# A change to a kernel

A Trainium2 kernel in Tile. Each change is traced through the code before it is run; then its result is given, and at the end why.

## The inputs

From the reference program:

~~~python
D_MODEL = 1024
BATCH = 1
SEQ = 512
DEPTH = 1
CHUNK = 64
Q_BLOCK = 128
HEAD_DIM = 64
N_HEADS_SB = 8
N_HEADS_FOX = 8
D_SB = N_HEADS_SB * HEAD_DIM
D_FOX = N_HEADS_FOX * HEAD_DIM
N_BRANCH = 2
IN_SIZES = (D_SB, D_SB, D_SB, D_SB,
            D_FOX, D_FOX, D_FOX, D_FOX,
            N_HEADS_FOX,
            N_BRANCH * D_MODEL)
D_IN = sum(IN_SIZES)
EPS = 1e-6
NEG_BIG = -1e30
N_MEM = 256
MIX_WIDTH = D_MODEL
DA_WIDTH = MIX_WIDTH // 2
CV_WIDTH = MIX_WIDTH - DA_WIDTH
DA_HEADS = 4
DA_VDIM = DA_WIDTH // DA_HEADS
DA_QKDIM = DA_VDIM // 2
ROT_DIM = DA_QKDIM // 4
ROPE_THETA = 500000.0
CV_KERNEL = 31
X_HEADS = 4
X_HEAD_DIM = D_MODEL // X_HEADS
D_FF = 2816
FFN_KERNEL = 3
Q_COLS = DA_HEADS * 2 * DA_QKDIM
K_COLS = DA_HEADS * 2 * DA_QKDIM
V_COLS = DA_HEADS * DA_VDIM
CV_COLS = 2 * CV_WIDTH
IN_COLS = Q_COLS + K_COLS + V_COLS + CV_COLS
_drawn_inputs = setup_inputs
def setup_inputs(seed=0):
    out = dict(first_inputs(seed))
    for name, value in second_inputs(seed + 1).items():
        if name != "x":
            out[name + "_2"] = value
    return out
def setup_inputs(seed=0):
    import zlib
    import numpy as np
    out = dict(_drawn_inputs(seed))
    spreads = {}
    factors = {'norm_g': 5.564,
     'b_gate': 8.0,
     'norm_mix_g_2': 3.1,
     'lam_q1_2': 8.0,
     'lam_k1_2': 2.839,
     'subln_g_2': 5.929,
     'cv_dw_b_2': 3.525,
     'cv_ln_g_2': 6.006,
     'cv_ln_b_2': 6.723,
     'norm_cross_g_2': 8.0,
     'norm_mem_g_2': 8.0,
     'norm_ffn_g_2': 3.988,
     'norm_final_g_2': 2.855}
    for name, (base, spread) in spreads.items():
        noise = np.random.default_rng([zlib.crc32(name.encode()), seed]).standard_normal(out[name].shape)
        drawn = base * np.exp(spread * noise) if base else spread * noise
        out[name] = __import__('jax').numpy.asarray(drawn.astype(out[name].dtype))
    for name, factor in factors.items():
        out[name] = (out[name] * factor).astype(out[name].dtype)
    return out
~~~

## The kernel

This version passes the check below. Parts that the changes do not touch are left out, as marked.

~~~python
from contextlib import ExitStack
import concourse.bass as bass
import concourse.tile as tile
from concourse import mybir
from concourse._compat import with_exitstack
F32 = mybir.dt.float32
F32R = mybir.dt.float32r
BF16 = mybir.dt.bfloat16
I32 = mybir.dt.int32
AF = mybir.ActivationFunctionType
ALU = mybir.AluOpType
AX = mybir.AxisListType
PSUM = bass.MemoryType.PSUM
DRAM = bass.MemoryType.DRAM
P = 128
T = 512
NT = 4
D = 1024
KD = 8
NM = 256
NF = 22
EPS = 1e-6
NEG = -1e30
LAM_INIT = 0.2
PI = 3.1415925
C2PI = (6.28125, 0.0019350051879882812, 3.019813448190689e-07)
UNITS = {}
N_UNITS = 0
def _add(name, n):
    global N_UNITS
    UNITS[name] = N_UNITS
    N_UNITS += n
for _name, _n in (
    ("mk", 8), ("mv", 8), ("ada", 24), ("va", 4), ("za", 4), ("zb", 4), ("qa", 4), ("ka", 4),
    ("wf", 1), ("vb", 4), ("qb", 4), ("kb", 4), ("g", 16), ("osb", 4), ("ofox", 4), ("wout", 8),
    ("u2", 8), ("v2", 4), ("q2", 4), ("k2", 4), ("wo2a", 4), ("wo2c", 4), ("cq", 8), ("co", 8),
    ("up", 44), ("down", 24),
):
    _add(_name, _n)
VEC = {}
N_VEC = 0
def _vadd(name, n):
    global N_VEC
    VEC[name] = (N_VEC, n)
    N_VEC += n
for _name, _n in (
    ("c", 8), ("b_shift", 8), ("b_scale", 8), ("b_mgate", 8), ("norm_g", 8), ("b_gate", 16),
    ("final_g", 8), ("g_mix", 8), ("g_cross", 8), ("g_mem", 8), ("g_ffn", 8), ("g_final", 8),
    ("subln", 1), ("cv_b", 4), ("ln_g", 4), ("ln_b", 4), ("cv_w", 4 * 31), ("ffn_w", 44 * 3),
    ("b_forget", 1), ("m_hi", 1), ("m_lo", 1),
):
    _vadd(_name, _n)
CST = {"ident": (0, 128), "freq": (128, 8), "msb": (136, 128), "mfox": (264, 128), "sel": (392, 256)}
N_CST = 648
START_LO = "P"
B1_LO = "DP"
B2_LO = "P"
DENSE_LO = "DP"
FFN_LO = "DP"
CONV_POOL = 7
@with_exitstack
def block_kernel(ctx, tc, wts, vec, lam_v, cst, x_t, mem_t, pos, out):
    nc = tc.nc
    pe, act, dve, pool = nc.tensor, nc.scalar, nc.vector, nc.gpsimd
    def f32(ap):
        return ap.bitcast(F32)
    const = ctx.enter_context(tc.tile_pool(name="const", bufs=1))
    wrp = ctx.enter_context(tc.tile_pool(name="wr", bufs=3))
    whp = ctx.enter_context(tc.tile_pool(name="wh", bufs=3))
    wlp = ctx.enter_context(tc.tile_pool(name="wl", bufs=3))
    hp = ctx.enter_context(tc.tile_pool(name="h", bufs=24))
    smp = ctx.enter_context(tc.tile_pool(name="small", bufs=2))
    dramp = ctx.enter_context(tc.tile_pool(name="dram", bufs=1, space=DRAM))
    ps = ctx.enter_context(tc.tile_pool(name="ps", bufs=1, space=PSUM))
    def ps_lin(n=T):
        return ps.tile([P, n], F32, tag="lin", bufs=3, name="lin")
    def ps_z():
        return ps.tile([P, T], F32, tag="z", bufs=3, name="z")
    def ps_pv():
        return ps.tile([P, T], F32, tag="pv", bufs=1, name="pv")
    def ps_sm():
        return ps.tile([P, T], F32, tag="sm", bufs=1, name="sm")
    def htile(dt=F32R):
        return hp.tile([P, T], dt, tag="h", name="h")
    def mm(o, lhsT, rhs, start, stop):
        pe.matmul(o, lhsT=lhsT, rhs=rhs, start=start, stop=stop, skip_group_check=True)
    def load(i, n=D):
        raw = wrp.tile([P, D], F32, tag="wr", name="wr")
        nc.sync.dma_start(out=raw[:, :n], in_=wts[i, :, :n])
        return raw
    lo_on = {"D": dve, "P": pool}
    lo_seq = ["D", 0]
    def lo_engine():
        lo_seq[1] += 1
        return lo_on[lo_seq[0][lo_seq[1] % len(lo_seq[0])]]
    def split(raw, n=D):
        hi = whp.tile([P, D], F32R, tag="wh", name="wh")
        lo = wlp.tile([P, D], F32R, tag="wl", name="wl")
        act.copy(out=hi[:, :n], in_=raw[:, :n])
        lo_engine().tensor_tensor(out=lo[:, :n], in0=raw[:, :n], in1=f32(hi[:, :n]), op=ALU.subtract)
        return hi, lo
    def unit(name, j, n=D):
        return split(load(UNITS[name] + j, n), n)
    def mm3(o, wh, wl, xh, xl, start, stop):
        mm(o, wh, xh, start, False)
        mm(o, wh, xl, False, False)
        mm(o, wl, xh, False, stop)
    def lin_k(o, w, off, xs, start=True, stop=True):
        wh, wl = w
        n = len(xs)
        for j, (xh, xl) in enumerate(xs):
            c = slice(off + j * P, off + (j + 1) * P)
            mm3(o, wh[:, c], wl[:, c], xh, xl, start and j == 0, stop and j == n - 1)
    def chunk(name, c, xs):
        o = ps_lin()
        lin_k(o, unit(name, c), 0, xs)
        return o
    def tok(name, xs, half):
        banks = [ps_lin(), ps_lin()]
        for kk in range(2):
            wh, wl = unit(name, 2 * half + kk)
            for j in range(4):
                k = 4 * kk + j
                xh, xl = xs[k]
                c = slice(j * 256, (j + 1) * 256)
                for i in range(NT):
                    o = banks[i // 2][:, (i % 2) * 256:(i % 2) * 256 + 256]
                    t = slice(i * P, (i + 1) * P)
                    mm(o, xh[:, t], wh[:, c], k == 0 and i % 2 == 0, False)
                    mm(o, xh[:, t], wl[:, c], False, False)
                    mm(o, xl[:, t], wh[:, c], False, k == 7)
        return banks
    def split_sb(src, hi=None, lo=None):
        hi = htile() if hi is None else hi
        lo = htile() if lo is None else lo
        act.copy(out=hi, in_=src)
        dve.tensor_tensor(out=lo, in0=src, in1=f32(hi), op=ALU.subtract)
        return hi, lo
    def scaled_split(src, g):
        hi, lo = htile(), htile()
        act.activation(out=hi, in_=src, func=AF.Identity, scale=g)
        dve.scalar_tensor_tensor(out=lo, in0=src, scalar=g, in1=f32(hi), op0=ALU.mult, op1=ALU.subtract)
        return hi, lo
    vecs = const.tile([P, N_VEC], F32, name="vecs")
    idf = const.tile([P, P + 8], F32, name="idf")
    start = ExitStack()
    st = start.enter_context(tc.tile_pool(name="start", bufs=1))
    memt = st.tile([P, KD, NM], F32, name="memt")
    xt0 = st.tile([P, KD, T], F32, name="xt0")
    csts = st.tile([P, N_CST], F32, name="csts")
# ... lines 151 to 155 left out
    def V(name, j=0, n=1):
        o = VEC[name][0] + j
        return vecs[:, o:o + n]
    def C(name):
        o, n = CST[name]
        return csts[:, o:o + n]
    ones = const.tile([P, P], F32, name="ones")
    dve.memset(ones, 1.0)
    ident = idf[:, :P]
    freq = idf[:, P:]
    identb = const.tile([P, P], BF16, name="identb")
    msb = const.tile([P, P], BF16, name="msb")
    mfox = const.tile([P, P], BF16, name="mfox")
    def col_sums(accs):
        o = ps_sm()
        for a, acc in enumerate(accs):
            for i in range(NT):
                pe.matmul(o[:, a * NT + i:a * NT + i + 1], lhsT=acc[:, i * P:(i + 1) * P],
                          rhs=ones[:, 0:1], start=True, stop=True)
        return o[:, :len(accs) * NT]
    def rsq_v(o, v):
        w = o.shape[1]
        y, t, g = (smp.tile([P, 16], F32, tag="rq" + n, name="rq")[:, :w] for n in "ytg")
        dve.tensor_scalar(out=y.bitcast(I32), in0=v.bitcast(I32), scalar1=1, scalar2=None,
                          op0=ALU.arith_shift_right)
        dve.tensor_scalar(out=y.bitcast(I32), in0=y.bitcast(I32), scalar1=-1, scalar2=0x5F3759DF,
                          op0=ALU.mult, op1=ALU.add)
        dve.tensor_scalar(out=g, in0=v, scalar1=-0.5, scalar2=None, op0=ALU.mult)
        for n in range(3):
            dve.tensor_tensor(out=t, in0=y, in1=y, op=ALU.mult)
            dve.tensor_tensor(out=t, in0=t, in1=g, op=ALU.mult)
            dve.scalar_tensor_tensor(out=o if n == 2 else y, in0=t, scalar=1.5, in1=y, op0=ALU.add, op1=ALU.mult)
    def rsq(o, src, n):
        v = smp.tile([P, 16], F32, tag="rv", name="rv")[:, :o.shape[1]]
        dve.tensor_scalar(out=v, in0=src, scalar1=1.0 / n, scalar2=EPS, op0=ALU.mult, op1=ALU.add)
        rsq_v(o, v)
    def bcast(col, o, nt=NT):
        dg = smp.tile([P, NT, P], F32, tag="dg", bufs=1, name="dg")
        for i in range(nt):
            dve.tensor_scalar(out=dg[:, i], in0=ident, scalar1=col[:, i:i + 1], scalar2=None, op0=ALU.mult)
        b = ps_sm()
        pe.matmul(b[:, :nt * P], lhsT=ones, rhs=dg[:, :nt].rearrange("p a b -> p (a b)"), start=True, stop=True)
        act.copy(out=o, in_=b[:, :nt * P])
    def add_squares(acc, src, first, scale=1.0):
        if first:
            act.activation(out=acc, in_=src, func=AF.Square, scale=scale)
        else:
            q = smp.tile([P, T], F32, tag="sq", name="sq")
            act.activation(out=q, in_=src, func=AF.Square, scale=scale)
            pool.tensor_tensor(out=acc, in0=acc, in1=q, op=ALU.add)
    msum = ps_sm()
    for k in range(KD):
        q = st.tile([P, NM], F32, tag="msq", bufs=2, name="msq")
        act.activation(out=q, in_=memt[:, k], func=AF.Square)
        for i in range(2):
            mm(msum[:, i:i + 1], q[:, i * P:(i + 1) * P], ones[:, 0:1], k == 0 and i == 0, k == KD - 1)
    mrc = st.tile([P, 2], F32, name="mrc")
    rsq(mrc, msum[:, :2], D)
    mrb = st.tile([P, NM], F32, name="mrb")
    bcast(mrc, mrb, 2)
    mh = st.tile([P, KD, NM], F32R, name="mh")
    ml = st.tile([P, KD, NM], F32R, name="ml")
    for k in range(KD):
        g = V("g_mem", k)
        act.activation(out=mh[:, k], in_=memt[:, k], func=AF.Identity, scale=g)
        dve.scalar_tensor_tensor(out=ml[:, k], in0=memt[:, k], scalar=g, in1=f32(mh[:, k]),
                                 op0=ALU.mult, op1=ALU.subtract)
    acc3 = st.tile([P, 3, D], F32, name="acc3")
    def ada_k(part, k):
        raw = st.tile([P, D], F32, tag="ar", bufs=3, name="ar")
        nc.sync.dma_start(out=raw, in_=wts[UNITS["ada"] + part * KD + k])
        if k == 0:
            dve.tensor_scalar(out=acc3[:, part], in0=raw, scalar1=V("c", 0), scalar2=None, op0=ALU.mult)
        else:
            dve.scalar_tensor_tensor(out=acc3[:, part], in0=raw, scalar=V("c", k), in1=acc3[:, part],
                                     op0=ALU.mult, op1=ALU.add)
    def ada_end(part):
        o = ps_sm()
        for j in range(KD):
            pe.matmul(o[:, j:j + 1], lhsT=acc3[:, part, j * P:(j + 1) * P], rhs=ones[:, 0:1], start=True, stop=True)
        return o[:, :KD]
    shift = const.tile([P, KD], F32, name="shift")
    gain = const.tile([P, KD], F32, name="gain")
    mgate = const.tile([P, KD], F32, name="mgate")
    kv_d = dramp.tile([4, P, D], F32, name="kv_d")
    ma_d = dramp.tile([KD, P, T], F32, name="ma_d")
    kts = st.tile([P, KD, NM], F32, name="kts")
    vts = st.tile([P, 2, D], F32, name="vts")
    ms = [(mh[:, k], ml[:, k]) for k in range(KD)]
    def mem_k(c):
        o = ps_lin()
        lin_k(o[:, :NM], unit("mk", c), 0, ms)
        dve.tensor_tensor(out=kts[:, c], in0=o[:, :NM], in1=mrb, op=ALU.mult)
    def mem_v(h):
        o = ps_lin()
        for kk in range(2):
            wh, wl = unit("mv", 2 * h + kk)
            for j in range(4):
                k = 4 * kk + j
                c = slice(j * 256, (j + 1) * 256)
                for i in range(2):
                    oo = o[:, i * 256:(i + 1) * 256]
                    t = slice(i * P, (i + 1) * P)
                    mm(oo, mh[:, k, t], wh[:, c], k == 0 and i == 0, False)
                    mm(oo, mh[:, k, t], wl[:, c], False, False)
                    mm(oo, ml[:, k, t], wh[:, c], False, k == 7)
# ... lines 262 to 265 left out
    xacc = st.tile([P, T], F32, name="xacc")
    xrc = st.tile([P, NT], F32, name="xrc")
    xrb = st.tile([P, T], F32, name="xrb")
    def x_in():
        for k in range(0, KD, 2):
            nc.sync.dma_start(out=xt0[:, k:k + 2], in_=x_t[k * P:(k + 2) * P].rearrange("(k p) t -> p k t", p=P))
        nc.sync.dma_start(out=csts, in_=cst)
        for k in range(KD):
            add_squares(xacc, xt0[:, k], k == 0)
        rsq(xrc, col_sums([xacc]), D)
        bcast(xrc, xrb)
        for k in range(KD):
            pool.tensor_tensor(out=xt0[:, k], in0=xt0[:, k], in1=xrb, op=ALU.mult)
# ... lines 279 to 293 left out
    for k in range(KD):
        xk = xt0[:, k]
        dve.tensor_scalar(out=xk, in0=xk, scalar1=gain[:, k:k + 1], scalar2=shift[:, k:k + 1],
                          op0=ALU.mult, op1=ALU.add)
        hs.append(split_sb(xk))
    dve.tensor_copy(out=identb, in_=ident)
    dve.tensor_copy(out=msb, in_=C("msb"))
    dve.tensor_copy(out=mfox, in_=C("mfox"))
    for i in range(2):
        nc.sync.dma_start(out=kv_d[i], in_=kts[:, 4 * i:4 * i + 4].rearrange("p a b -> p (a b)"))
# ... lines 304 to 307 left out
    dve.tensor_tensor(out=mgate, in0=o, in1=V("b_mgate", 0, KD), op=ALU.add)
    lamv = st.tile([P, 256], F32, name="lamv")
    nc.sync.dma_start(out=lamv, in_=lam_v)
    lamt = st.tile([P, 2, 64], F32, name="lamt")
    lams = st.tile([P, 2], F32, name="lams")
    lv = lamv.rearrange("p (a b d) -> p a b d", a=2, b=2)
    dve.tensor_tensor(out=lamt, in0=lv[:, :, 0], in1=lv[:, :, 1], op=ALU.mult)
    dve.tensor_reduce(out=lams, in_=lamt, axis=AX.X, op=ALU.add)
    act.activation(out=lams, in_=lams, func=AF.Exp)
    lam = const.tile([P, 1], F32, name="lam")
    dve.tensor_tensor(out=lam, in0=lams[:, 0:1], in1=lams[:, 1:2], op=ALU.subtract)
    dve.tensor_scalar(out=lam, in0=lam, scalar1=LAM_INIT, scalar2=None, op0=ALU.add)
    start.close()
    ROWS = (((0, 0),), ((1, 0), (3, 384)), ((2, 0),))
    BW = (512, 512, 256)
    COLS = (((3, 0),), ((2, 0), (0, 384)), ((1, 0),))
    def qk_tiles(ap, n=10):
        return [ap.tile([P, T], F32R, tag="qk", bufs=n, name="qk") for _ in range(5)]
    E, O = slice(0, 64), slice(64, 128)
    def q_stack(o, scale, qe, qo):
        act.activation(out=qe[E], in_=o[E], func=AF.Copy, scale=scale)
        act.activation(out=qo[O], in_=o[O], func=AF.Copy, scale=scale)
        dve.scalar_tensor_tensor(out=qe[O], in0=o[E], scalar=scale, in1=f32(qe[E]), op0=ALU.mult, op1=ALU.subtract)
        dve.scalar_tensor_tensor(out=qo[E], in0=o[O], scalar=scale, in1=f32(qo[O]), op0=ALU.mult, op1=ALU.subtract)
    def k_stack(o, ke, ko, kl):
        act.copy(out=ke[E], in_=o[E])
        act.copy(out=ko[O], in_=o[O])
        nc.sync.dma_start(out=f32(ke[O]), in_=f32(ke[E]))
        nc.sync.dma_start(out=f32(ko[E]), in_=f32(ko[O]))
        dve.tensor_tensor(out=kl[E], in0=o[E], in1=f32(ke[E]), op=ALU.subtract)
        dve.tensor_tensor(out=kl[O], in0=o[O], in1=f32(ko[O]), op=ALU.subtract)
    def row_scores(zz, i, odd, qkt, mask, first, extra=None):
        qe, qo, ke, ko, kl = qkt
        q, k, r = (qo, ko, O) if odd else (qe, ke, E)
        t = slice(i * P, (i + 1) * P)
        mm(zz, q[:, t], k[:, i * P:], first, False)
        mm(zz, q[r, t], kl[r, i * P:], False, False)
        if extra is not None:
            sel, f = extra
            mm(zz, sel, f[:, i * P:], False, False)
        mm(zz[:, :P], identb, mask, False, True)
    def transposed(pt, ap):
        out_ = {}
        where = {i: (b, o) for b, parts in enumerate(ROWS) for i, o in parts}
        for b, parts in enumerate(COLS):
            z = ps_z()
            for c, o in parts:
                for i in range(c + 1):
                    rb_, ro = where[i]
                    ro += (c - i) * P
                    pe.transpose(z[:, o + i * P:o + (i + 1) * P], pt[rb_][:, ro:ro + P], ident)
            hi = ap.tile([P, BW[b]], F32R, tag=f"th{b}", bufs=1, name="th")
            lo = ap.tile([P, BW[b]], F32R, tag=f"tl{b}", bufs=1, name="tl")
            split_sb(z[:, :BW[b]], hi, lo)
            for c, o in parts:
                w = (c + 1) * P
                out_[c] = (hi[:, o:o + w], lo[:, o:o + w])
        return out_
    def p_tiles(ap):
        return [ap.tile([P, BW[b]], F32, tag=f"p{b}", bufs=2, name="p") for b in range(3)]
    b1 = ExitStack()
    b1p = b1.enter_context(tc.tile_pool(name="b1", bufs=1))
    gp = b1.enter_context(tc.tile_pool(name="gp", bufs=1))
    selr = gp.tile([P, 2, P], F32R, name="selr")
    sels = gp.tile([P, 2, P], F32, name="sels")
    nc.sync.dma_start(out=sels.rearrange("p a b -> p (a b)"), in_=cst[:, CST["sel"][0]:])
    pool.tensor_scalar(out=selr, in0=sels, scalar1=1.0, scalar2=None, op0=ALU.mult)
    at_st = ExitStack()
    ap = at_st.enter_context(tc.tile_pool(name="att", bufs=1))
    def values(name):
        v = ap.tile([P, NT, 4, 4, 64], F32R, tag="v", name="v")
        for half in range(2):
            for tp, o in enumerate(tok(name, hs, half)):
                for a in range(2):
                    i = 2 * tp + a
                    src = o[:, a * 256:(a + 1) * 256].rearrange("p (j e d) -> p j e d", j=2, e=2)
                    vi = v[:, i, 2 * half:2 * half + 2]
                    act.copy(out=vi[:, :, 0:4:3], in_=src)
                    dve.tensor_tensor(out=vi[:, :, 1:3], in0=src, in1=f32(vi[:, :, 0:4:3]), op=ALU.subtract)
        return v
    def silu(name, c):
        o = chunk(name, c, hs)
        t = ap.tile([P, T], F32, tag="zs", bufs=4, name="zs")
        act.activation(out=t, in_=o, func=AF.Sigmoid)
        dve.tensor_tensor(out=t, in0=o, in1=t, op=ALU.mult)
        return t
    def qk(qn, kn, c):
        qe, qo, ke, ko, kl = qkt = qk_tiles(ap)
        q_stack(chunk(qn, c, hs), 0.125, qe, qo)
        k_stack(chunk(kn, c, hs), ke, ko, kl)
        return qkt
    def head_out(v, p, odd, tt, zs):
        pv = ps_pv()
        for c in (3, 2, 1, 0):
            w = (c + 1) * P
            vs = v[:, c, p, 2 * odd:2 * odd + 2].rearrange("p a d -> p (a d)")
            mm(pv[:, :w], vs, tt[c][0], c == 3, False)
            mm(pv[:, :w], vs, tt[c][1], False, c == 0)
        r, x = (O, E) if odd else (E, O)
        y = ap.tile([P, T], F32, tag="y", bufs=2, name="y")
        act.copy(out=y[r], in_=pv[x])
        dve.tensor_tensor(out=y[r], in0=pv[r], in1=y[r], op=ALU.add)
        pool.tensor_tensor(out=zs[r], in0=zs[r], in1=y[r], op=ALU.mult)
    def stick_head(qkt, v, p, odd, zs):
        pt = p_tiles(ap)
        for b, parts in enumerate(ROWS):
            z = ps_z()
            w = BW[b]
            for i, o in parts:
                row_scores(z[:, o:o + T - i * P], i, odd, qkt, msb, o == 0)
            om = ap.tile([P, T], F32, tag="om", bufs=2, name="om")
            act.activation(out=om[:, :w], in_=z[:, :w], func=AF.Sigmoid, scale=-1.0)
            act.activation(out=pt[b], in_=z[:, :w], func=AF.Sigmoid)
            for i, o in parts:
                e = o + T - i * P - 1
                dve.tensor_tensor_scan(out=om[:, o:e], data0=om[:, o:e], data1=om[:, o:e], initial=1.0,
                                       op0=ALU.mult, op1=ALU.bypass)
                (dve if b == 0 else pool).tensor_tensor(out=pt[b][:, o + 1:e + 1], in0=pt[b][:, o + 1:e + 1],
                                                        in1=om[:, o:e], op=ALU.mult)
        head_out(v, p, odd, transposed(pt, ap), zs)
    lo_seq[0] = B1_LO
    ya = []
# ... lines 430 to 434 left out
        zs = silu("za", p)
# ... lines 436 to 443 left out
    ft = gp.tile([P, T], F32, tag="f", bufs=3, name="ft")
    fm = gp.tile([P, T], F32, tag="f", bufs=3, name="fm")
    nF = gp.tile([P, T], F32R, name="nF")
# ... lines 447 to 454 left out
    fh = gp.tile([P, T], F32R, tag="f", bufs=3, name="fh")
# ... lines 456 to 459 left out
    def gate_chunk(c):
        o = chunk("g", c, hs)
        t = gp.tile([P, T], F32, tag="gt", bufs=8, name="gt")
        act.activation(out=t, in_=o, func=AF.Sigmoid, bias=V("b_gate", c))
        return t
    g0 = []
    def first_branch(j):
        w = unit("osb", j)
        for b in range(2):
            o = ps_lin()
            lin_k(o, w, b * 512, ya)
            c = 2 * j + b
            dve.tensor_tensor(out=g0[c], in0=o, in1=g0[c], op=ALU.mult)
            nc.sync.dma_start(out=ma_d[c], in_=g0[c])
    def fox_head(qkt, v, p, odd, zs):
        pt = p_tiles(ap)
        q32 = slice(32 * p, 32 * p + 32)
        for b, parts in enumerate(ROWS):
# ... lines 478 to 481 left out
            for i, o in parts:
                zz = z[:, o:o + T - i * P]
                pp = pt[b][:, o:o + T - i * P]
                nm = smp.tile([P, 1], F32, tag="nm", bufs=4, name="nm")
                dve.reduce_max(out=nm, in_=zz, axis=AX.X, negate=True)
                sm = smp.tile([P, 1], F32, tag="smc", bufs=4, name="smc")
# ... lines 488 to 508 left out
    xr_st = ctx.enter_context(tc.tile_pool(name="xres", bufs=1, side="right"))
    xr = xr_st.tile([P, KD, T], F32, name="xr")
# ... lines 511 to 514 left out
    for j in range(4):
        w = unit("ofox", j)
        for b in range(2):
# ... lines 518 to 520 left out
            ma = gp.tile([P, T], F32, tag="f", bufs=3, name="ma")
            nc.sync.dma_start(out=ma, in_=ma_d[c])
            dve.tensor_tensor(out=g1[c], in0=o, in1=g1[c], op=ALU.mult)
            dve.tensor_tensor(out=g1[c], in0=g1[c], in1=ma, op=ALU.add)
            merged.append(split_sb(g1[c]))
    gfm = const.tile([P, KD], F32, name="gfm")
    dve.tensor_tensor(out=gfm, in0=V("final_g", 0, KD), in1=V("g_mix", 0, KD), op=ALU.mult)
    nacc = xr_st.tile([P, 2, T], F32, name="nacc")
    us = []
    for c in range(KD):
        o = chunk("wout", c, merged)
        xc = xr[:, c]
        dve.scalar_tensor_tensor(out=xc, in0=o, scalar=mgate[:, c:c + 1], in1=xc, op0=ALU.mult, op1=ALU.add)
        us.append(scaled_split(xc, gfm[:, c:c + 1]))
        add_squares(nacc[:, 0], xc, c == 0)
        add_squares(nacc[:, 1], xc, c == 0, scale=V("final_g", c))
    b1.close()
    r1c = const.tile([P, NT], F32, name="r1c")
    r12c = const.tile([P, NT], F32, name="r12c")
    rb = xr_st.tile([P, 2, T], F32, name="rb")
    cs = col_sums([nacc[:, 0], nacc[:, 1]])
    t4 = const.tile([P, NT], F32, name="t4")
    t5 = const.tile([P, NT], F32, name="t5")
    dve.tensor_scalar(out=t4, in0=cs[:, 0:NT], scalar1=1.0 / D, scalar2=EPS, op0=ALU.mult, op1=ALU.add)
    dve.tensor_scalar(out=t5, in0=cs[:, NT:2 * NT], scalar1=1.0 / D, scalar2=None, op0=ALU.mult)
    dve.scalar_tensor_tensor(out=t5, in0=t4, scalar=EPS, in1=t5, op0=ALU.mult, op1=ALU.add)
    rsq_v(r12c, t5)
    bcast(r12c, rb[:, 0])
    rsq_v(r1c, t4)
    bcast(r1c, rb[:, 1])
    for c in range(KD):
        dve.scalar_tensor_tensor(out=xr[:, c], in0=xr[:, c], scalar=V("final_g", c), in1=rb[:, 1],
                                 op0=ALU.mult, op1=ALU.mult)
    b2 = ExitStack()
    b2p = b2.enter_context(tc.tile_pool(name="b2", bufs=1))
    lo_seq[0] = B2_LO
    PADW = T + 30
    cps = []
    for c in range(4):
        cp = b2p.tile([P, PADW], F32, tag="cp", bufs=5, name="cp")
        pool.memset(cp[:, T:], 0.0)
        oa = chunk("u2", c, us)
        ob = chunk("u2", 4 + c, us)
        sg = b2p.tile([P, T], F32, tag="cpr", bufs=2, name="sg")
        dve.tensor_tensor(out=cp[:, :T], in0=oa, in1=rb[:, 0], op=ALU.mult)
        dve.tensor_tensor(out=sg, in0=ob, in1=rb[:, 0], op=ALU.mult)
        act.activation(out=sg, in_=sg, func=AF.Sigmoid)
        pool.tensor_tensor(out=cp[:, :T], in0=cp[:, :T], in1=sg, op=ALU.mult)
        cps.append(cp)
    posi = b2p.tile([P, NT], I32, name="posi")
    nc.sync.dma_start(out=posi, in_=pos)
    posf = b2p.tile([P, NT], F32, name="posf")
    dve.tensor_copy(out=posf, in_=posi)
    ang = b2p.tile([P, NT, 8], F32, name="ang")
    rk = b2p.tile([P, NT, 8], F32, name="rk")
    rkh = b2p.tile([P, NT, 8], F32, name="rkh")
    cosb = b2p.tile([P, NT, 8], F32, name="cosb")
    sinb = b2p.tile([P, NT, 8], F32, name="sinb")
    for i in range(NT):
        dve.tensor_scalar(out=ang[:, i], in0=freq, scalar1=posf[:, i:i + 1], scalar2=None, op0=ALU.mult)
    MAGIC = 12582912.0
    def ts(o, i, a, op):
        dve.tensor_scalar(out=o, in0=i, scalar1=a, scalar2=None, op0=op)
    ts(rk, ang, 0.15915494309189535, ALU.mult)
    ts(rk, rk, MAGIC, ALU.add)
    ts(rk, rk, -MAGIC, ALU.add)
    ts(rkh, rk, MAGIC * 2048.0, ALU.add)
    ts(rkh, rkh, -MAGIC * 2048.0, ALU.add)
    dve.tensor_tensor(out=rk, in0=rk, in1=rkh, op=ALU.subtract)
    for cc in C2PI:
        for kk in (rkh, rk):
# ... lines 592 to 597 left out
    sg8 = b2p.tile([P, 1], F32, name="sg8")
    dve.tensor_scalar(out=sg8, in0=V("subln"), scalar1=1.0 - LAM_INIT, scalar2=None, op0=ALU.mult)
    def rotated(name, half):
        res = []
        for tp, o in enumerate(tok(name, us, half)):
            qs = htile(F32).rearrange("p (a b) -> p a b", a=2)
            for a in range(2):
                act.activation(out=qs[:, a], in_=o[:, a * 256:(a + 1) * 256], func=AF.Copy,
                               scale=r12c[:, 2 * tp + a:2 * tp + a + 1])
            g = qs.rearrange("p a (g d) -> p a g d", d=64)
            t1, t2 = g[:, :, :, 0:8], g[:, :, :, 8:16]
            cb = cosb[:, 2 * tp:2 * tp + 2].unsqueeze(2).to_broadcast([P, 2, 4, 8])
            sb_ = sinb[:, 2 * tp:2 * tp + 2].unsqueeze(2).to_broadcast([P, 2, 4, 8])
            ra, rb_, rc, rd = (smp.tile([P, 2, 4, 8], F32, tag="ro" + x, name="ro") for x in "abcd")
            dve.tensor_tensor(out=ra, in0=t1, in1=cb, op=ALU.mult)
            dve.tensor_tensor(out=rb_, in0=t2, in1=sb_, op=ALU.mult)
            dve.tensor_tensor(out=rc, in0=t2, in1=cb, op=ALU.mult)
            dve.tensor_tensor(out=rd, in0=t1, in1=sb_, op=ALU.mult)
            dve.tensor_tensor(out=t1, in0=ra, in1=rb_, op=ALU.subtract)
            dve.tensor_tensor(out=t2, in0=rc, in1=rd, op=ALU.add)
            res.append(qs)
        return res
    def head_t(qs, a):
        z = ps_z()
        for i in range(NT):
            pe.transpose(z[:, i * P:(i + 1) * P], qs[i // 2][:, i % 2, a * P:(a + 1) * P], ident)
        return z
    v2h = b2p.tile([P, NT, T], F32R, name="v2h")
    v2l = b2p.tile([P, NT, T], F32R, name="v2l")
    def values2(half):
        for tp, o in enumerate(tok("v2", us, half)):
            for a in range(2):
                i = 2 * tp + a
                oo = o[:, a * 256:(a + 1) * 256]
                s = (slice(None), i, slice(half * 256, half * 256 + 256))
                act.activation(out=v2h[s], in_=oo, func=AF.Copy, scale=r12c[:, i:i + 1])
                dve.scalar_tensor_tensor(out=v2l[s], in0=oo, scalar=r12c[:, i:i + 1], in1=f32(v2h[s]),
                                         op0=ALU.mult, op1=ALU.subtract)
    at = []
    arc = b2p.tile([P, 4, NT], F32, name="arc")
    def diff_head(h, qs, ks):
        qe, qo, ke, ko, kl = qkt = qk_tiles(b2p, 11)
        q_stack(head_t(qs, h % 2), 0.125, qe, qo)
        k_stack(head_t(ks, h % 2), ke, ko, kl)
        pt = [b2p.tile([P, BW[b]], F32, tag=f"p{b}", bufs=2, name="p") for b in range(3)]
        for b, parts in enumerate(ROWS):
            for i, o in parts:
                n = T - i * P
                pp = [pt[b][:, o:o + n], b2p.tile([P, T], F32, tag="pq", bufs=2, name="pq")[:, :n]]
                sc = []
                for m in range(2):
                    z = ps_z()[:, :n]
                    row_scores(z, i, m, qkt, mfox, True)
                    nm = smp.tile([P, 1], F32, tag="nm", bufs=4, name="nm")
                    dve.reduce_max(out=nm, in_=z, axis=AX.X, negate=True)
                    s_ = smp.tile([P, 1], F32, tag="smc", bufs=4, name="smc")
                    act.activation(out=pp[m], in_=z, func=AF.Exp, bias=nm, accum_out=s_)
                    dve.reciprocal(out=s_, in_=s_)
                    sc.append(s_)
                dve.tensor_tensor(out=sc[1], in0=sc[1], in1=lam, op=ALU.mult)
                dve.tensor_scalar(out=pp[1], in0=pp[1], scalar1=sc[1], scalar2=None, op0=ALU.mult)
                dve.scalar_tensor_tensor(out=pp[0], in0=pp[0], scalar=sc[0], in1=pp[1],
                                         op0=ALU.mult, op1=ALU.subtract)
        tt = transposed(pt, b2p)
        pv = ps_pv()
        for c in (3, 2, 1, 0):
            hc = slice(h * P, (h + 1) * P)
            mm3(pv[:, :(c + 1) * P], v2h[:, c, hc], v2l[:, c, hc], tt[c][0], tt[c][1], c == 3, c == 0)
        ah = b2p.tile([P, T], F32, tag="at", bufs=4, name="ah")
        aq = smp.tile([P, T], F32, tag="sq", name="aq")
        act.copy(out=ah, in_=pv)
        act.activation(out=aq, in_=pv, func=AF.Square)
        dve.tensor_copy(out=arc[:, h], in_=col_sums([aq]))
        at.append(ah)
    for half in range(2):
        qs = rotated("q2", half)
        ks = rotated("k2", half)
        values2(half)
        for a in range(2):
            diff_head(2 * half + a, qs, ks)
    cacc = []
    for c in range(4):
        cp = cps[c]
        def tap(j):
            return cp[:, 30 - j:30 - j + T], V("cv_w", c * 31 + j)
        ca = b2p.tile([P, PADW], F32, tag="cp", bufs=5, name="ca")[:, :T]
        x_, w_ = tap(0)
        dve.tensor_scalar(out=ca, in0=x_, scalar1=w_, scalar2=V("cv_b", c), op0=ALU.mult, op1=ALU.add)
        cb_ = rb[:, 1]
        for j in range(1, 1 + CONV_POOL):
            x_, w_ = tap(j)
            if j == 1:
                act.activation(out=cb_, in_=x_, func=AF.Copy, scale=w_)
            else:
                pr = b2p.tile([P, T], F32, tag="cpr", bufs=2, name="cpr")
# ... lines 693 to 697 left out
        dve.tensor_tensor(out=ca, in0=ca, in1=cb_, op=ALU.add)
        cacc.append(ca)
    lsum = nacc[:, 0]
    pool.tensor_tensor(out=lsum, in0=cacc[0], in1=cacc[1], op=ALU.add)
    pool.tensor_tensor(out=lsum, in0=lsum, in1=cacc[2], op=ALU.add)
    dve.tensor_tensor(out=lsum, in0=lsum, in1=cacc[3], op=ALU.add)
    muc = b2p.tile([P, NT], F32, name="muc")
    mub = nacc[:, 1]
    dve.tensor_scalar(out=muc, in0=col_sums([lsum]), scalar1=1.0 / T, scalar2=None, op0=ALU.mult)
    bcast(muc, mub)
    for c in range(4):
        dve.tensor_tensor(out=cacc[c], in0=cacc[c], in1=mub, op=ALU.subtract)
        add_squares(lsum, cacc[c], c == 0)
    rsq(muc, col_sums([lsum]), T)
    bcast(muc, mub)
    y2c = []
    for c in range(4):
        dve.tensor_tensor(out=cacc[c], in0=cacc[c], in1=mub, op=ALU.mult)
        act.activation(out=cacc[c], in_=cacc[c], func=AF.Silu, scale=V("ln_g", c), bias=V("ln_b", c))
        y2c.append(split_sb(cacc[c]))
    y2a = []
    rsq(arc.rearrange("p a b -> p (a b)"), arc.rearrange("p a b -> p (a b)"), P)
    for h in range(4):
        ar = smp.tile([P, T], F32, tag="sq", name="ar")
        bcast(arc[:, h], ar)
        dve.tensor_tensor(out=at[h], in0=at[h], in1=ar, op=ALU.mult)
        y2a.append(scaled_split(at[h], sg8))
    lo_seq[0] = DENSE_LO
    for j in range(4):
        w = unit("wo2a", j)
        for b in range(2):
            c = 2 * j + b
            o = ps_lin()
            lin_k(o, w, b * 512, y2a)
            dve.tensor_tensor(out=xr[:, c], in0=o, in1=xr[:, c], op=ALU.add)
    us = []
    for j in range(4):
        w = unit("wo2c", j)
        for b in range(2):
            c = 2 * j + b
            o = ps_lin()
            lin_k(o, w, b * 512, y2c)
            xc = xr[:, c]
            dve.tensor_tensor(out=xc, in0=o, in1=xc, op=ALU.add)
            us.append(scaled_split(xc, V("g_cross", c)))
            add_squares(nacc[:, 0], xc, c == 0)
    b2.close()
    rsq(r1c, col_sums([nacc[:, 0]]), D)
    bcast(r1c, rb[:, 0])
    b3 = ExitStack()
    b3p = b3.enter_context(tc.tile_pool(name="b3", bufs=1))
    kvs = []
    for i in range(4):
        raw = wrp.tile([P, D], F32, tag="wr", name="wr")
        nc.sync.dma_start(out=raw, in_=kv_d[i])
        hi = b3p.tile([P, D], F32R, name=f"kvh{i}")
        lo = b3p.tile([P, D], F32R, name=f"kvl{i}")
        act.copy(out=hi, in_=raw)
        pool.tensor_tensor(out=lo, in0=raw, in1=f32(hi), op=ALU.subtract)
        kvs.append((hi, lo))
    os_ = []
    def cross_q(h):
        qh = []
        for a in range(2):
            o = chunk("cq", 2 * h + a, us)
            qf = b3p.tile([P, T], F32, tag="qf", bufs=2, name="qf")
            dve.scalar_tensor_tensor(out=qf, in0=o, scalar=1.0 / 16.0, in1=rb[:, 0], op0=ALU.mult, op1=ALU.mult)
            hi, lo = (b3p.tile([P, T], F32R, tag="cq", bufs=8, name="cq") for _ in range(2))
            qh.append(split_sb(qf, hi=hi, lo=lo))
        return qh
    def cross_head(h, qh):
        pt = b3p.tile([P, NT, NM], F32, tag="pt", bufs=2, name="pt")
        for tp in range(2):
            z = ps_z()
            for b in range(2):
                i = 2 * tp + b
                t = slice(i * P, (i + 1) * P)
                for a in range(2):
                    c = 2 * h + a
                    kh, kl = kvs[c // 4]
                    kc = slice((c % 4) * NM, (c % 4 + 1) * NM)
                    mm3(z[:, b * NM:(b + 1) * NM], qh[a][0][:, t], qh[a][1][:, t], kh[:, kc], kl[:, kc],
                        a == 0 and b == 0, a == 1)
            nm = smp.tile([P, 2], F32, tag="nm2", bufs=4, name="nm2")
            z3 = z.rearrange("p (a b) -> p a b", a=2)
            dve.reduce_max(out=nm, in_=z3, axis=AX.X, negate=True)
            sm = smp.tile([P, 2], F32, tag="sm2", bufs=4, name="sm2")
            for b in range(2):
                act.activation(out=pt[:, 2 * tp + b], in_=z3[:, b], func=AF.Exp, bias=nm[:, b:b + 1],
                               accum_out=sm[:, b:b + 1])
            dve.reciprocal(out=sm, in_=sm)
            for b in range(2):
                dve.tensor_scalar(out=pt[:, 2 * tp + b], in0=pt[:, 2 * tp + b], scalar1=sm[:, b:b + 1], scalar2=None,
                                   op0=ALU.mult)
        ptt = []
        for j in range(2):
            z = ps_z()
            for i in range(NT):
                pe.transpose(z[:, i * P:(i + 1) * P], pt[:, i, j * P:(j + 1) * P], ident)
            hi = b3p.tile([P, T], F32R, tag="pth", bufs=3, name="pth")
            lo = b3p.tile([P, T], F32R, tag="ptl", bufs=3, name="ptl")
            ptt.append(split_sb(z, hi=hi, lo=lo))
        for a in range(2):
            pv = ps_pv()
            cc = slice(h * NM + a * P, h * NM + (a + 1) * P)
            for j in range(2):
                vh, vl = kvs[2 + j]
                mm3(pv, vh[:, cc], vl[:, cc], ptt[j][0], ptt[j][1], j == 0, j == 1)
            os_.append(split_sb(pv))
    nxt = cross_q(0)
    for h in range(4):
        cur = nxt
        cross_head(h, cur)
        if h < 3:
            nxt = cross_q(h + 1)
    us = []
    for c in range(KD):
        o = chunk("co", c, os_)
        xc = xr[:, c]
        dve.tensor_tensor(out=xc, in0=o, in1=xc, op=ALU.add)
        us.append(scaled_split(xc, V("g_ffn", c)))
        add_squares(nacc[:, 0], xc, c == 0)
    b3.close()
    rsq(r1c, col_sums([nacc[:, 0]]), D)
    bcast(r1c, rb[:, 0])
    b4 = ExitStack()
    b4p = b4.enter_context(tc.tile_pool(name="b4", bufs=1))
    zs = []
    lo_seq[0] = FFN_LO
    def ztile(i):
        if i < 4:
            return htile()
        return b4p.tile([P, T], F32R, tag="zz", bufs=2 * (NF - 4), name="zz")
    def conv3(c):
        o = chunk("up", c, us)
        up = b4p.tile([P, T + 2], F32, tag="up", bufs=2, name="up")
        pool.memset(up[:, T:], 0.0)
        dve.tensor_tensor(out=up[:, :T], in0=o, in1=rb[:, 0], op=ALU.mult)
        r = b4p.tile([P, T], F32, tag="cv", bufs=3, name="cv")
        act.activation(out=r, in_=up[:, 2:], func=AF.Copy, scale=V("ffn_w", c * 3))
        for j in (1, 2):
            dve.scalar_tensor_tensor(out=r, in0=up[:, 2 - j:2 - j + T], scalar=V("ffn_w", c * 3 + j), in1=r,
                                     op0=ALU.mult, op1=ALU.add)
        return r
    for i in range(NF):
# ... lines 843 to 846 left out
        hi, lo = ztile(i), ztile(i)
        zs.append(split_sb(a, hi=hi, lo=lo))
    lo_seq[0] = DENSE_LO
    for c in range(KD):
# ... lines 851 to 866 left out
    def cols(w):
        k, n = w.shape
        return w.reshape(k // P, P, n // P, P).transpose(2, 1, 0, 3).reshape(n // P, P, k)
    def halves(w):
        n = w.shape[1]
        return w.reshape(2, 4, P, n // 256, 256).transpose(3, 0, 2, 1, 4).reshape(n // 128, P, D)
# ... lines 873 to 903 left out
    def put(name, v):
        o, n = VEC[name]
        vec[:, o:o + n] = v.reshape(n, P).T
# ... lines 907 to 929 left out
    lam = np.concatenate([np.broadcast_to(i[k], (P, 64)) for k in ("lam_q1_2", "lam_k1_2", "lam_q2_2", "lam_k2_2")], 1)
# ... lines 931 to 944 left out
def _build(arrays):
    import concourse.bacc as _bacc
    nc = _bacc.Bacc("TRN2", target_bir_lowering=False, num_devices=1)
    ins, args = {}, []
    for name, a in arrays.items():
        ins[f"in_{name}"] = a
        args.append(nc.dram_tensor(f"in_{name}", a.shape, mybir.dt.from_np(a.dtype), kind="ExternalInput").ap())
    args.append(nc.dram_tensor("out_0", (D, T), F32, kind="ExternalOutput").ap())
    with tile.TileContext(nc, schedule_with_timeline_sim=True) as tc:
        block_kernel(tc, *args)
    return nc, ins
def kernel(**inputs):
    import numpy as np
    from concourse.bass_utils import run_bass_kernel_spmd as _run
    nc, ins = _build(_layout({k: np.asarray(v) for k, v in inputs.items()}))
    r = _run(nc, [ins], core_ids=[0])
    return np.ascontiguousarray(r.results[0]["out_0"].T[::-1])[None]
~~~

## The check

Each version is built for the chip and then run in the instruction-level simulator with its race detector on. The run must end, and the outputs must be finite and agree with the reference within bounds. A version can fail by a data race, a semaphore race, a deadlock, NaN or inf, wrong values, a read of memory that it has not written, or a refusal by the build. The simulator fills memory that was never written with NaN and refuses most reads of bytes that still belong to an earlier tile. Tile gives a tile its slot at its first write; tiles of one tag take their slots in the order in which the code first writes them, while other ready work may be reordered; a deadlock over slots is found when the kernel is built.

## Change 1, to the kernel above

~~~diff
--- before.py
+++ after.py
@@ -33,7 +33,7 @@
 for _name, _n in (
     ("mk", 8), ("mv", 8), ("ada", 24), ("va", 4), ("za", 4), ("zb", 4), ("qa", 4), ("ka", 4),
     ("wf", 1), ("vb", 4), ("qb", 4), ("kb", 4), ("g", 16), ("osb", 4), ("ofox", 4), ("wout", 8),
-    ("u2", 8), ("v2", 4), ("q2", 4), ("k2", 4), ("wo2a", 4), ("wo2c", 4), ("cq", 8), ("co", 8),
+    ("u2", 8), ("v2", 4), ("q2", 4), ("k2", 4), ("wo2c", 4), ("wo2a", 4), ("cq", 8), ("co", 8),
     ("up", 44), ("down", 24),
 ):
     _add(_name, _n)
@@ -58,6 +58,7 @@
 DENSE_LO = "DP"
 FFN_LO = "DP"
 CONV_POOL = 7
+QK_BUFS = 8
 @with_exitstack
 def block_kernel(ctx, tc, wts, vec, lam_v, cst, x_t, mem_t, pos, out):
     nc = tc.nc
@@ -174,6 +175,15 @@
                           rhs=ones[:, 0:1], start=True, stop=True)
         return o[:, :len(accs) * NT]
     def rsq_v(o, v):
+        w = o.shape[1]
+        t = smp.tile([P, 16], F32, tag="rq", name="rq")[:, :w]
+        act.activation(out=t, in_=v, func=AF.Sqrt)
+        dve.reciprocal(out=o, in_=t)
+        dve.tensor_tensor(out=t, in0=o, in1=o, op=ALU.mult)
+        dve.tensor_tensor(out=t, in0=t, in1=v, op=ALU.mult)
+        dve.tensor_scalar(out=t, in0=t, scalar1=-0.5, scalar2=1.5, op0=ALU.mult, op1=ALU.add)
+        dve.tensor_tensor(out=o, in0=o, in1=t, op=ALU.mult)
+    def rsq_bits(o, v):
         w = o.shape[1]
         y, t, g = (smp.tile([P, 16], F32, tag="rq" + n, name="rq")[:, :w] for n in "ytg")
         dve.tensor_scalar(out=y.bitcast(I32), in0=v.bitcast(I32), scalar1=1, scalar2=None,
@@ -317,6 +327,8 @@
     lam = const.tile([P, 1], F32, name="lam")
     dve.tensor_tensor(out=lam, in0=lams[:, 0:1], in1=lams[:, 1:2], op=ALU.subtract)
     dve.tensor_scalar(out=lam, in0=lam, scalar1=LAM_INIT, scalar2=None, op0=ALU.add)
+    nlam = const.tile([P, 1], F32, name="nlam")
+    dve.tensor_scalar(out=nlam, in0=lam, scalar1=-1.0, scalar2=None, op0=ALU.mult)
     start.close()
     ROWS = (((0, 0),), ((1, 0), (3, 384)), ((2, 0),))
     BW = (512, 512, 256)
@@ -633,31 +645,29 @@
                 act.activation(out=v2h[s], in_=oo, func=AF.Copy, scale=r12c[:, i:i + 1])
                 dve.scalar_tensor_tensor(out=v2l[s], in0=oo, scalar=r12c[:, i:i + 1], in1=f32(v2h[s]),
                                          op0=ALU.mult, op1=ALU.subtract)
-    at = []
-    arc = b2p.tile([P, 4, NT], F32, name="arc")
     def diff_head(h, qs, ks):
-        qe, qo, ke, ko, kl = qkt = qk_tiles(b2p, 11)
+        qe, qo, ke, ko, kl = qkt = qk_tiles(b2p, QK_BUFS)
         q_stack(head_t(qs, h % 2), 0.125, qe, qo)
         k_stack(head_t(ks, h % 2), ke, ko, kl)
-        pt = [b2p.tile([P, BW[b]], F32, tag=f"p{b}", bufs=2, name="p") for b in range(3)]
+        pt, pq = ([b2p.tile([P, BW[b]], F32, tag=f"p{b}", bufs=4, name="p") for b in range(3)] for _ in range(2))
+        s0 = smp.tile([P, NT], F32, tag="s0", name="s0")
         for b, parts in enumerate(ROWS):
+            zs = [ps_z(), ps_z()]
+            for m in range(2):
+                for i, o in parts:
+                    row_scores(zs[m][:, o:o + T - i * P], i, m, qkt, mfox, o == 0)
             for i, o in parts:
-                n = T - i * P
-                pp = [pt[b][:, o:o + n], b2p.tile([P, T], F32, tag="pq", bufs=2, name="pq")[:, :n]]
-                sc = []
+                n = slice(o, o + T - i * P)
+                nm = smp.tile([P, 2], F32, tag="nm2", bufs=4, name="nm2")
+                s_ = smp.tile([P, 1], F32, tag="smc", bufs=4, name="smc")
                 for m in range(2):
-                    z = ps_z()[:, :n]
-                    row_scores(z, i, m, qkt, mfox, True)
-                    nm = smp.tile([P, 1], F32, tag="nm", bufs=4, name="nm")
-                    dve.reduce_max(out=nm, in_=z, axis=AX.X, negate=True)
-                    s_ = smp.tile([P, 1], F32, tag="smc", bufs=4, name="smc")
-                    act.activation(out=pp[m], in_=z, func=AF.Exp, bias=nm, accum_out=s_)
-                    dve.reciprocal(out=s_, in_=s_)
-                    sc.append(s_)
-                dve.tensor_tensor(out=sc[1], in0=sc[1], in1=lam, op=ALU.mult)
-                dve.tensor_scalar(out=pp[1], in0=pp[1], scalar1=sc[1], scalar2=None, op0=ALU.mult)
-                dve.scalar_tensor_tensor(out=pp[0], in0=pp[0], scalar=sc[0], in1=pp[1],
-                                         op0=ALU.mult, op1=ALU.subtract)
+                    dve.reduce_max(out=nm[:, m:m + 1], in_=zs[m][:, n], axis=AX.X, negate=True)
+                act.activation(out=pq[b][:, n], in_=zs[1][:, n], func=AF.Exp, bias=nm[:, 1:2], accum_out=s_)
+                act.activation(out=pt[b][:, n], in_=zs[0][:, n], func=AF.Exp, bias=nm[:, 0:1], accum_out=s0[:, i:i + 1])
+                dve.reciprocal(out=s_, in_=s_)
+                dve.scalar_tensor_tensor(out=s_, in0=s0[:, i:i + 1], scalar=nlam, in1=s_, op0=ALU.mult, op1=ALU.mult)
+                dve.scalar_tensor_tensor(out=pt[b][:, n], in0=pq[b][:, n], scalar=s_, in1=pt[b][:, n],
+                                         op0=ALU.mult, op1=ALU.add)
         tt = transposed(pt, b2p)
         pv = ps_pv()
         for c in (3, 2, 1, 0):
@@ -667,14 +677,21 @@
         aq = smp.tile([P, T], F32, tag="sq", name="aq")
         act.copy(out=ah, in_=pv)
         act.activation(out=aq, in_=pv, func=AF.Square)
-        dve.tensor_copy(out=arc[:, h], in_=col_sums([aq]))
-        at.append(ah)
+        dve.scalar_tensor_tensor(out=s0, in0=s0, scalar=EPS, in1=s0, op0=ALU.mult, op1=ALU.mult)
+        dve.scalar_tensor_tensor(out=s0, in0=col_sums([aq]), scalar=1.0 / P, in1=s0, op0=ALU.mult, op1=ALU.add)
+        rsq_bits(s0, s0)
+        ar = smp.tile([P, T], F32, tag="sq", name="ar")
+        bcast(s0, ar)
+        dve.tensor_tensor(out=ah, in0=ah, in1=ar, op=ALU.mult)
+        y2a.append((ah, None))
+    y2a = []
     for half in range(2):
         qs = rotated("q2", half)
         ks = rotated("k2", half)
         values2(half)
         for a in range(2):
             diff_head(2 * half + a, qs, ks)
+    y2a = [scaled_split(t, sg8) for t, _ in y2a]
     cacc = []
     for c in range(4):
         cp = cps[c]
@@ -715,28 +732,21 @@
         dve.tensor_tensor(out=cacc[c], in0=cacc[c], in1=mub, op=ALU.mult)
         act.activation(out=cacc[c], in_=cacc[c], func=AF.Silu, scale=V("ln_g", c), bias=V("ln_b", c))
         y2c.append(split_sb(cacc[c]))
-    y2a = []
-    rsq(arc.rearrange("p a b -> p (a b)"), arc.rearrange("p a b -> p (a b)"), P)
-    for h in range(4):
-        ar = smp.tile([P, T], F32, tag="sq", name="ar")
-        bcast(arc[:, h], ar)
-        dve.tensor_tensor(out=at[h], in0=at[h], in1=ar, op=ALU.mult)
-        y2a.append(scaled_split(at[h], sg8))
     lo_seq[0] = DENSE_LO
+    for j in range(4):
+        w = unit("wo2c", j)
+        for b in range(2):
+            c = 2 * j + b
+            o = ps_lin()
+            lin_k(o, w, b * 512, y2c)
+            dve.tensor_tensor(out=xr[:, c], in0=o, in1=xr[:, c], op=ALU.add)
+    us = []
     for j in range(4):
         w = unit("wo2a", j)
         for b in range(2):
             c = 2 * j + b
             o = ps_lin()
             lin_k(o, w, b * 512, y2a)
-            dve.tensor_tensor(out=xr[:, c], in0=o, in1=xr[:, c], op=ALU.add)
-    us = []
-    for j in range(4):
-        w = unit("wo2c", j)
-        for b in range(2):
-            c = 2 * j + b
-            o = ps_lin()
-            lin_k(o, w, b * 512, y2c)
             xc = xr[:, c]
             dve.tensor_tensor(out=xc, in0=o, in1=xc, op=ALU.add)
             us.append(scaled_split(xc, V("g_cross", c)))
~~~

### Trace

1. Hunks in order.
- UNITS: `wo2c` and `wo2a` swap places in the table.
- `QK_BUFS = 8` is added.
- A new `rsq_v` uses Sqrt, reciprocal and one Newton step on tag "rq". The old body becomes `rsq_bits`.
- `nlam = -lam` is a new [P,1] const tile.
- `diff_head`: tag "qk" in b2p goes from 11 to 8 slots. Tags p0..p2 go from 2 to 4 slots and also hold `pq`; tag "pq" goes. Two "z" banks are taken per b. `s0` [P,4] and `nm` [P,2] are new.
- The tail of `diff_head` normalises each head with `rsq_bits(s0, s0)` and `bcast`.
- `y2a` is split into 8 tiles of tag "h" before the convolution instead of after `y2c`.
- The old `arc` block is removed. The `wo2c` loop now precedes the `wo2a` loop, which makes the new `us`.

2. Unit order. The kernel loads through `UNITS[name] + j`. The packing in `_layout` is left out, so whether it follows the table is not shown, and nothing is concluded from it.

3. New `rsq_v`. Does aliasing of `o` and `v` break it? It writes `o` at `dve.reciprocal(out=o, in_=t)` and reads `v` two lines later. `rsq` passes a fresh "rv" tile as `v`. The direct calls are `rsq_v(r12c, t5)` and `rsq_v(r1c, t4)`, both with distinct tiles. Every `v` holds a positive EPS term, so Sqrt and reciprocal stay finite. The Newton step roughly squares the relative error of the Sqrt table. `rsq_bits(s0, s0)` reads `v` in lines one and three and writes `o` only at n == 2, so that alias is harmless.

4. "qk" with 8 slots. A head writes qe, qo, ke, ko, kl, which is 5 slots. Head 1 takes 3 free slots, and its ko and kl wait for head 0's `row_scores`. Those depend only on head 0's own tiles. Does "z" close a cycle? `head_t(ks)` of head 1 holds one z slot while waiting, and head 0 needs two of the remaining slots. Tiles of tag z are first written in code order, so head 0's z tiles all precede it. Five live tiles fit in eight.

5. Scores in PSUM. For b=1, parts are (1,0) and (3,384). Part 1 writes columns 0:384 with `first` true and part 3 writes 384:512 with `o == 0` false. The Trainium skill page "PSUM — Partial Sum Buffer" states that the first flagged matmul clears the written bits of the whole bank on its quadrants, and that a later unflagged matmul overwrites where the bit is clear. All 128 partitions are written, so part 3 overwrites and then accumulates. For b=2, columns 0:256 match BW 256. `zs` holds 2 of 3 z slots, and both are released by their own reduce and Exp.

6. Arithmetic. `s_` becomes s0·(−lam)/s1, and pt becomes e0 − lam·(s0/s1)·e1, which is s0 times the old value. The normaliser is 1/sqrt(sum/128 + EPS·s0²), so s0 cancels against the old form. `s0[:, i]` is written for i = 0, 1, 3, 2 by `accum_out`, all four columns before the tail reads them. Column i, partition p is token i·128+p, as in `col_sums`. The second `scalar_tensor_tensor` has one PSUM input. `nlam` is written before `start.close()`. On "sq" (2 slots), `aq` and `ar` alternate and each is read within its head. On "sm", `col_sums` is read before `bcast` writes the slot.

7. SBUF space in b2p, per partition. "qk" drops 3 × 2048 = 6144 bytes and "pq" drops 2 × 2048 = 4096. The p tags gain 2 × (2048 + 2048 + 1024) = 10240. The net is zero, and the small tiles add a few hundred bytes.

8. Tag "h", `bufs=24`, in the passing code. During the heads, `us` holds 16 slots (8 chunks × hi, lo). `rotated` takes 2 per call, so qs and ks add 4, and both halves fit in 24. `us` is last read by `values2(1)`. Then `y2c` takes 8 and `y2a` takes 8, making 16. The `wo2a` loop allocates no h tile and reads `y2a` for the last time, leaving 8. The `wo2c` loop reads `y2c` while writing 16 new `us` tiles: 8 + 16 = 24, which equals the constant.

9. Tag "h" after the change. The code order is `y2a` (8 tiles), `y2c` (8), then `us` (16). When `y2a` is written, the old `us`, qs and ks are dead, so 8 slots are held, and `y2c` raises that to 16. The `wo2c` loop allocates none, and `y2c` is last read in `lin_k(o, w, b * 512, y2c)` at j=3, b=1. In the `wo2a` loop:
- c=0 needs 2 slots. Eight are free even before `y2c` is released, and 16 after.
- c=3 brings `us` to 8 tiles; `y2c` can be released for the later ones, because no `wo2c` matmul waits for a new `us` tile.
- c=7 brings 8 `y2a` + 16 `us` = 24.
No write of `us` waits on a `y2a` slot, so the count again reaches exactly 24.

10. Does the convolution take h tiles while `y2a` is held? The printed lines use tags "cp" and "cpr" and `rb[:, 1]`. Lines 693 to 697 are left out. Even so, 16 slots are free there. "at" has 4 slots for 4 heads, each read by `scaled_split`.

11. Weights. Each `unit` in the swapped loops takes one wr, wh and wl slot, released after its two `lin_k` calls. `add_squares(nacc[:, 0], xc, c == 0)` stays in the last loop, after both additions into `xr[:, c]`, and after the last use of `lsum`.

12. Pool tags. "nm2" with `bufs=4` and [P,2] matches its use in `cross_head`. The tags p0..p2 with `bufs=4` live in b2p, separate from the `ap` pool. One head holds 2 of 4 slots per tag. "s0" has 2 slots and is dead after `bcast`. The name `zs` inside `diff_head` is local. `y2a = []` is bound before the first call of `diff_head`, and the rebinding follows the last.

13. Scalars on VectorE. `scalar=nlam` and `scalar=s_` are fp32 [P,1] SBUF operands starting at partition 0, like their tensor inputs. The row maximum gives s0, s1 ≥ 1 and at most 512, so the ratio is finite and `rsq_bits` sees a positive normal value.

14. Weighing. No printed line yields a fault. The riskiest new access is the unflagged score write at columns 384:512, closed by `o == 0` flagging the first matmul in each fresh bank. The "h" count is closed at 24 by `y2c` dying before the `wo2a` loop. The open risks are the unseen packing behind the swapped units and a tight SBUF total that cannot be formed. The version is expected to pass.

Verdict before the run: it passes the check (chance of passing: 77 in 100).

### Result

The version passed the check.

## Why change 1 passed

A near version failed with a data race:

~~~text
PsumBankConflict: PSUM bank conflict (core 0): PE WRITE(z_5660) and the earlier PE WRITE(z_5660) both use PSUM bank 4, partitions 0-31, and nothing orders them: the earlier instruction is PE instruction #3340 and engine PE is only synchronized with PE instructions through #3310. PSUM collision: two Tensor Engine matmuls from different row tiles (stationary operands at SBUF partitions 0 and 64, tiling mode 64x128) write the same PSUM bank quadrant (partitions 0-127 and 0-127) without ordering. The PE array runs different row tiles of one tiling mode concurrently; on trn2 this is NRT error 1004 (PSUM_COLLISION) at 4 or more fp32 columns per matmul and silently wrong sums at 1-2 columns.
[cut]
~~~

From that version to this one:

~~~diff
--- before.py
+++ after.py
@@ -653,22 +653,14 @@
         s0 = smp.tile([P, NT], F32, tag="s0", name="s0")
         for b, parts in enumerate(ROWS):
-            w = BW[b]
-            if 2 * w <= T:
-                zb = ps_z()
-                zs = [zb[:, :w], zb[:, w:2 * w]]
-            else:
-                zs = [ps_z(), ps_z()]
+            zs = [ps_z(), ps_z()]
             for m in range(2):
                 for i, o in parts:
-                    row_scores(zs[m][:, o:o + T - i * P], i, m, qkt, mfox, o == 0 and (m == 0 or 2 * w > T))
+                    row_scores(zs[m][:, o:o + T - i * P], i, m, qkt, mfox, o == 0)
             for i, o in parts:
                 n = slice(o, o + T - i * P)
                 nm = smp.tile([P, 2], F32, tag="nm2", bufs=4, name="nm2")
                 s_ = smp.tile([P, 1], F32, tag="smc", bufs=4, name="smc")
-                if 2 * w <= T:
-                    dve.reduce_max(out=nm, in_=zb[:, :2 * w].rearrange("p (a b) -> p a b", a=2), axis=AX.X, negate=True)
-                else:
-                    for m in range(2):
-                        dve.reduce_max(out=nm[:, m:m + 1], in_=zs[m][:, n], axis=AX.X, negate=True)
+                for m in range(2):
+                    dve.reduce_max(out=nm[:, m:m + 1], in_=zs[m][:, n], axis=AX.X, negate=True)
                 act.activation(out=pq[b][:, n], in_=zs[1][:, n], func=AF.Exp, bias=nm[:, 1:2], accum_out=s_)
                 act.activation(out=pt[b][:, n], in_=zs[0][:, n], func=AF.Exp, bias=nm[:, 0:1], accum_out=s0[:, i:i + 1])
~~~

The new score block in `diff_head` is the place most exposed. `row_scores` issues `mm(zz, q[r, t], kl[r, i * P:], False, False)` with a 64-partition stationary operand: `r` is `E` (partitions 0:64) for m = 0 and `O` (64:128) for m = 1. These are different row tiles. The Trainium skill page "PSUM — Partial Sum Buffer" states that different row tiles cannot access one bank at the same time, that software must order them, and that a collision raises status 1004. The message agrees with it.

The near version, for b = 2 (`2 * w <= T`, w = 256), put both m in one tile: `zs = [zb[:, :w], zb[:, w:2 * w]]`. Disjoint columns did not help. The message names two PE writes of `z_5660` in bank 4, with stationary operands at partitions 0 and 64, likely the `kl` matmuls of m = 0 and m = 1.

`zs = [ps_z(), ps_z()]` keeps this version right. Both tiles are live together, so they sit in different banks, and each receives one value of `r` only, including both parts of b = 1. The kernel before the change took a fresh `ps_z()` per m. The simulator pass settles nothing about the chip (not run).

The trace in hindsight. Steps 5 and 9 carried the forecast, but the trace missed the real risk. Step 5 noted that `zs` holds 2 of 3 z slots, yet tested only the written bits, never the row tiles at partitions 0 and 64; step 14 ranked the unflagged write at 384:512 highest. Step 11 is false in "takes one wr, wh and wl slot, released after its two `lin_k` calls": the wr tile `raw` is last read in `split`; only wh and wl last that long. Step 4 is false in "head 0 needs two of the remaining slots": by its own next sentence, all z tiles of head 0 have their slots before `head_t(ks)` of head 1 is written, so its conclusion stands without that clause. Steps 2 and 10 rested on left-out lines, step 7 on a total not formed. The pass settles the unit packing and the SBUF space.

To carry over. When a change regroups score matmuls into PSUM tiles, check the start partition of each stationary operand narrower than 128 partitions, and confirm that unordered writes from different row tiles of one tiling mode do not share a PSUM bank quadrant, since disjoint columns are not enough.
